# A change to a kernel

A Trainium2 kernel in Tile. Each change is traced through the code before it is run; then its result is given, and at the end why.

## The inputs

From the reference program:

~~~python
D_MODEL = 1024
BATCH = 1
SEQ = 1024
DEPTH = 1
D_FF = 2816
CONV_K = 4
CHUNK = 64
EPS = 1e-6
GDN_HEADS = 8
GDN_HEAD_DIM = 128
GDN_W = GDN_HEADS * GDN_HEAD_DIM
SSM_HEADS = 16
SSM_HEAD_DIM = 64
SSM_GROUPS = 2
SSM_STATE = 128
SSM_W = SSM_HEADS * SSM_HEAD_DIM
SSM_BC_W = 2 * SSM_GROUPS * SSM_STATE
MIX_W = GDN_W + SSM_W
IN_W = 4 * GDN_W + 2 * GDN_HEADS + 2 * SSM_W + SSM_BC_W + SSM_HEADS
DT_MIN = 0.001
DT_MAX = 0.1
A_MIN = 1.0
A_MAX = 16.0
kernel_name = "hybrid_gdn_mamba2_macaron"
_drawn_inputs = setup_inputs
def setup_inputs(seed: int = 0) -> dict:
    key = jax.random.key(seed)
    ks = jax.random.split(key, 23)
    f32 = jnp.float32
    def dense(k, shape, fan_in):
        return jax.random.normal(k, shape, f32) * (fan_in ** -0.5)
    def gain(k, shape):
        return 1.0 + 0.02 * jax.random.normal(k, shape, f32)
    def dt_bias(k, n):
        dt = jnp.exp(jax.random.uniform(k, (DEPTH, n), f32, math.log(DT_MIN), math.log(DT_MAX)))
        return dt + jnp.log(-jnp.expm1(-dt))
    def a_log(k, n):
        return jnp.log(jax.random.uniform(k, (DEPTH, n), f32, A_MIN, A_MAX))
    return {
        "x": jax.random.normal(ks[0], (BATCH, SEQ, D_MODEL), f32),
        "ffn1_norm": gain(ks[1], (DEPTH, D_MODEL)),
        "ffn1_w_gate": dense(ks[2], (DEPTH, D_MODEL, D_FF), D_MODEL),
        "ffn1_w_up": dense(ks[3], (DEPTH, D_MODEL, D_FF), D_MODEL),
        "ffn1_w_down": dense(ks[4], (DEPTH, D_FF, D_MODEL), D_FF),
        "mix_norm": gain(ks[5], (DEPTH, D_MODEL)),
        "w_in": dense(ks[6], (DEPTH, D_MODEL, IN_W), D_MODEL),
        "gdn_conv_w": dense(ks[7], (DEPTH, CONV_K, 3 * GDN_W), CONV_K),
        "gdn_a_log": a_log(ks[8], GDN_HEADS),
        "gdn_dt_bias": dt_bias(ks[9], GDN_HEADS),
        "gdn_norm_w": gain(ks[10], (DEPTH, GDN_HEAD_DIM)),
        "ssm_conv_w": dense(ks[11], (DEPTH, CONV_K, SSM_W + SSM_BC_W), CONV_K),
        "ssm_conv_b": 0.02 * jax.random.normal(ks[12], (DEPTH, SSM_W + SSM_BC_W), f32),
        "ssm_a_log": a_log(ks[13], SSM_HEADS),
        "ssm_dt_bias": dt_bias(ks[14], SSM_HEADS),
        "ssm_d": 1.0 + 0.1 * jax.random.normal(ks[15], (DEPTH, SSM_HEADS), f32),
        "ssm_norm_w": gain(ks[16], (DEPTH, SSM_W)),
        "w_out": dense(ks[17], (DEPTH, MIX_W, D_MODEL), MIX_W),
        "ffn2_norm": gain(ks[18], (DEPTH, D_MODEL)),
        "ffn2_w_gate": dense(ks[19], (DEPTH, D_MODEL, D_FF), D_MODEL),
        "ffn2_w_up": dense(ks[20], (DEPTH, D_MODEL, D_FF), D_MODEL),
        "ffn2_w_down": dense(ks[21], (DEPTH, D_FF, D_MODEL), D_FF),
        "final_norm": gain(ks[22], (D_MODEL,)),
    }
def setup_inputs(seed=0):
    import zlib
    import numpy as np
    out = dict(_drawn_inputs(seed))
    spreads = {}
    factors = {'ffn1_norm': 5.068,
     'mix_norm': 2.769,
     'gdn_norm_w': 53.665,
     'ssm_conv_b': 19.326,
     'ssm_norm_w': 119.6,
     'ffn2_norm': 28.744,
     'final_norm': 22.579,
     'ssm_d': 39.44}
    for name, (base, spread) in spreads.items():
        noise = np.random.default_rng([zlib.crc32(name.encode()), seed]).standard_normal(out[name].shape)
        drawn = base * np.exp(spread * noise) if base else spread * noise
        out[name] = jnp.asarray(drawn.astype(out[name].dtype))
    for name, factor in factors.items():
        out[name] = (out[name] * factor).astype(out[name].dtype)
    return out
~~~

## The kernel

This version passes the check below. Parts that the changes do not touch are left out, as marked.

~~~python
from contextlib import ExitStack, nullcontext
import numpy as np
import concourse.bacc as bacc
import concourse.bass as bass
import concourse.tile as tile
from concourse import bass_utils, mybir
from concourse._compat import with_exitstack
from concourse.masks import make_identity
F32 = mybir.dt.float32
F32R = mybir.dt.float32r
I32 = mybir.dt.int32
BF16 = mybir.dt.bfloat16
AF = mybir.ActivationFunctionType
ALU = mybir.AluOpType
AX = mybir.AxisListType
PSUM = bass.MemoryType.PSUM
DRAM = bass.MemoryType.DRAM
P = 128
L = 1024
D = 1024
NB = L // P
NK = D // P
D_FF = 2816
NF2 = D_FF // 256
EPS = 1e-6
GH = 8
SH = 16
NG = GH + SH
DOWN_STEPS = [(i, min(2, NF2 - i)) for i in range(0, NF2, 2)]
COL_Q, COL_K, COL_V, COL_GZ = 0, 1024, 2048, 3072
COL_BA = 4096
COL_SZ = 4112
COL_XS = 5136
COL_B = 6160
COL_C = 6416
COL_DT = 6672
NEG = -1.0e30
@with_exitstack
def kernel_body(
    ctx: ExitStack, tc: tile.TileContext,
    x, ffn1_norm, ffn1_w_gate, ffn1_w_up, ffn1_w_down, mix_norm, w_in,
    gdn_conv_w, gdn_a_log, gdn_dt_bias, gdn_norm_w,
    ssm_conv_w, ssm_conv_b, ssm_a_log, ssm_dt_bias, ssm_d, ssm_norm_w, w_out,
    ffn2_norm, ffn2_w_gate, ffn2_w_up, ffn2_w_down, final_norm, out,
):
    nc = tc.nc
    V, A, G, T = nc.vector, nc.scalar, nc.gpsimd, nc.tensor
    ps = ctx.enter_context(tc.tile_pool(name="ps", bufs=1, space=PSUM))
    dram = ctx.enter_context(tc.tile_pool(name="dram", bufs=1, space=DRAM))
    const = ctx.enter_context(tc.tile_pool(name="const", bufs=1))
    wp = ctx.enter_context(tc.tile_pool(name="wp", bufs=2))
    ha = ctx.enter_context(tc.tile_pool(name="ha", bufs=1, reuse_waits="tile"))
    PS_BUFS = {"pj": 3, "mx": 2, "sc": 2, "oo": 1}
    def psum(tag):
        return ps.tile([P, 512], F32, name="ps_" + tag, tag=tag, bufs=PS_BUFS[tag])
    x_v = x[0].rearrange("(b p) d -> p b d", p=P)
    out_v = out[0].rearrange("(b p) d -> p b d", p=P)
    x_scr = dram.tile([P, NB, D], F32, name="x_scr")
    z_scr = [dram.tile([P, L], F32, name=f"z_scr{i}") for i in range(GH)]
# ... lines 60 to 66 stand in the diff
    ident = const.tile([P, P], F32, name="ident")
    make_identity(nc, ident)
    triu = const.tile([P, P], F32, name="triu")
    G.memset(triu, 1.0)
    G.affine_select(out=triu, in_=triu, compare_op=ALU.is_ge, fill=0.0, base=0,
                    pattern=[[1, P]], channel_multiplier=-1)
    ones = const.tile([P, P], F32, name="ones")
    G.memset(ones, 1.0)
    cols = const.tile([P, 96 + 48 + 12 + 9 + 24], F32, name="cols")
    cw_g = cols[:, 0:96].rearrange("p (t c) -> p t c", t=4)
    cw_s = cols[:, 96:144].rearrange("p (t c) -> p t c", t=4)
    cb_s = cols[:, 144:156]
    nw = cols[:, 156:165]
    nrm = [cols[:, 165 + 8 * i:173 + 8 * i] for i in range(3)]
    def load_cols(pool):
        st = pool.tile([96, P], F32, name="colst", tag="q")
        st2 = pool.tile([93, P], F32, name="colst2", tag="q")
        G.dma_start(out=st, in_=gdn_conv_w[0].rearrange("t (c p) -> (t c) p", p=P))
        G.dma_start(out=st2[0:48], in_=ssm_conv_w[0].rearrange("t (c p) -> (t c) p", p=P))
        G.dma_start(out=st2[48:60], in_=ssm_conv_b[0].rearrange("(c p) -> c p", p=P))
        G.dma_start(out=st2[60:61], in_=gdn_norm_w)
        G.dma_start(out=st2[61:69], in_=ssm_norm_w[0].rearrange("(c p) -> c p", p=P))
        for i, w in enumerate((ffn1_norm, mix_norm, ffn2_norm)):
            G.dma_start(out=st2[69 + 8 * i:77 + 8 * i], in_=w[0].rearrange("(c p) -> c p", p=P))
        pc = psum("mx")
        T.transpose(pc[:, 0:96], st, ident[0:96, 0:96])
        last = T.transpose(pc[:, 96:189], st2, ident[0:93, 0:93])
        return last, V.tensor_copy(cols, pc[:, 0:189])
    def rsqrt_into(pool, y, v, tag):
        n = v.shape[1]
        V.tensor_scalar(out=y.bitcast(I32), in0=v.bitcast(I32), scalar1=-0.5,
                        scalar2=1597463007.0, op0=ALU.mult, op1=ALU.add)
        t = pool.tile([P, n], F32, name="rs_t", tag=tag)
        for _ in range(3):
            V.scalar_tensor_tensor(out=t, in0=y, scalar=-0.5, in1=v, op0=ALU.mult, op1=ALU.mult)
            V.tensor_tensor(out=t, in0=t, in1=y, op=ALU.mult)
            V.scalar_tensor_tensor(out=y, in0=t, scalar=1.5, in1=y, op0=ALU.add, op1=ALU.mult)
    def mm3(o, wh, wl, mh, ml, first, last):
        T.matmul(o, lhsT=wh, rhs=mh, start=first, stop=False)
        T.matmul(o, lhsT=wh, rhs=ml, start=False, stop=False)
        return T.matmul(o, lhsT=wl, rhs=mh, start=False, stop=last)
    def wsplit(pool, st, tag):
        sh = list(st.shape)
        hi = pool.tile(sh, F32R, name="whi" + tag, tag="whi" + tag)
        lo = pool.tile(sh, F32R, name="wlo" + tag, tag="wlo" + tag)
        for j in range(2):
            if sh[1] < NK:
                n = sh[1] // 2
                sl = (slice(None), slice(j * n, (j + 1) * n))
            else:
                sl = (slice(None), slice(None), slice(j * P, (j + 1) * P))
            A.copy(out=hi[sl], in_=st[sl])
            V.tensor_tensor(out=lo[sl], in0=st[sl], in1=hi[sl].bitcast(F32), op=ALU.subtract)
        return hi, lo
    def load_cols_w(w, c0, c1=None):
        st = wp.tile([P, NK, 256], F32, name="wst", tag="wst")
        wv = w.rearrange("(k p) c -> p k c", p=P)
        if c1 is None:
            nc.sync.dma_start(out=st, in_=wv[:, :, c0:c0 + 256])
        else:
            nc.sync.dma_start(out=st[:, :, 0:P], in_=wv[:, :, c0:c0 + P])
            nc.sync.dma_start(out=st[:, :, P:2 * P], in_=wv[:, :, c1:c1 + P])
        return wsplit(wp, st, "")
    def load_rows_w(pool, w, r0, tag):
        st = wp.tile([P, 2, D], F32, name="wst", tag="wst")
        nc.sync.dma_start(out=st, in_=w[r0:r0 + 256].rearrange("(c p) d -> p c d", p=P))
        return wsplit(pool, st, tag)
    def blocks(pool, name):
        t = [pool.tile([P, D], F32, name=name, tag=f"x{b}") for b in range(NB)]
        return t
    def rms_stats(pool, xt, b0, nb, junk):
        ss = pool.tile([P, nb], F32, name="ss")
        for i in range(nb):
            A.activation(out=junk, in_=xt[b0 + i], func=AF.Square, accum_out=ss[:, i:i + 1])
        v = pool.tile([P, nb], F32, name="ssv")
        V.tensor_scalar(out=v, in0=ss, scalar1=1.0 / D, scalar2=EPS, op0=ALU.mult, op1=ALU.add)
        r = pool.tile([P, nb], F32, name="rstd")
        rsqrt_into(pool, r, v, "rst")
        return r
    def normalise(half, pool, xt, tags=None, jtag=None):
# ... lines 147 to 164 left out
    def normalise_pairs(pool, xt, jtag):
        junk = ha.tile([P, 2, D], BF16, name="junk2", tag=jtag)
        sums = [pool.tile([P, 2], F32, name="ss") for _ in range(2)]
# ... lines 168 to 245 left out
    A_GROUPS = ((3, 2, 1, 5), (4, 7, 6))
# ... lines 247 to 278 left out
        prod(H, bank, st, m, True)
        if t is not None:
            A.copy(out=t, in_=bank)
            st[f"m{m}"] = t
    def first_products(pool, H, ops):
        for st in ops:
            open_bank(H, st, "c21", 2, pool.tile([P, 512], F32, name="m2f"))
            prod(H, st["c21"], st, 4, False)
        for st in ops:
            open_bank(H, st, "c12", 3, pool.tile([P, 512], F32, name="m3", tag="q"))
    def gate_up_all(pool, H, w_gate, w_up, scr, raws, ops, last, work, tail, side):
        todo = [(p, w) for p in range(NF2) for w in (w_gate, w_up)]
        loads = todo[4:]
        def wtile(gate, name):
            return work.tile([P, 512], F32, name=name, tag="sg" if gate else "mu", bufs=8 if gate else 3)
        def next_load():
            raws.pop(0)
            if loads:
                pn, wn = loads.pop(0)
                raws.append(a_load(wn, pn))
        for c, m in (("c22", 6), ("c11", 7)):
            for j, st in enumerate(ops):
                open_bank(H, st, c, m, wtile(True, f"m{m}"), ("pj", "oo")[j])
            if m == 6:
                for st in ops:
                    prod(H, st["c12"], st, 5, False)
        s12, s21 = (wtile(True, name) for name in ("sg12", "sg21"))
        nxt = [{}]
        def gated(o, bank, j):
            if j == 0:
                return A.activation(out=o, in_=bank, func=AF.Silu)
            return V.tensor_tensor(out=o, in0=bank, in1=o, op=ALU.mult)
        with tc.issue_after(last[0].ins), tc.issue_after(last[1].ins):
            for j, st in enumerate(ops):
                q, pp = st["m3"], st["m2"]
                V.tensor_tensor(out=q, in0=q, in1=pp, op=ALU.subtract)
                V.tensor_tensor(out=pp, in0=st["c21"], in1=q, op=ALU.add)
                V.tensor_tensor(out=pp, in0=pp, in1=st["c12"], op=ALU.subtract)
                if j == 0:
                    gated(s12, st["c12"], 0)
                    silu = gated(s21, st["c21"], 0)
                    grp = a_ops(pool, *((raws[0], m, nxt[0]) for m in A_GROUPS[0]))
        with tc.issue_after(silu.ins), tc.issue_after(grp[0].ins), tc.issue_after(grp[1].ins):
            grp = a_ops(pool, *((raws[0], m, nxt[0]) for m in A_GROUPS[1]))
        next_load()
        with tc.issue_after(grp[1].ins):
            gated(s12, ops[1]["c12"], 1)
            gated(s21, ops[1]["c21"], 1)
            for st in ops:
                V.tensor_tensor(out=st["m2"], in0=st["m7"], in1=st["m2"], op=ALU.add)
                V.tensor_tensor(out=st["m6"], in0=st["m6"], in1=st["m3"], op=ALU.add)
        for st in ops:
            open_bank(H, st, "c1", 1, None, "sc")
        def first_hid(after):
            with tc.issue_after(after[1].ins):
                for j, st in enumerate(ops):
                    pp, r = st["m2"], st["m6"]
                    V.tensor_tensor(out=pp, in0=st["c1"], in1=pp, op=ALU.add)
                    V.tensor_tensor(out=r, in0=st["c1"], in1=r, op=ALU.add)
                    if j == 0:
                        A.activation(out=pp, in_=pp, func=AF.Silu)
                        A.activation(out=r, in_=r, func=AF.Silu)
                        s11, s22 = pp, r
                V.tensor_tensor(out=s11, in0=pp, in1=s11, op=ALU.mult)
                V.tensor_tensor(out=s22, in0=r, in1=s22, op=ALU.mult)
                hid_store(work, scr, 0, s12, s22, s11, s21)
        sg = None
        for i, (p, w) in enumerate(todo):
            if i < 2:
                continue
            gate = w is w_gate
            st = nxt.pop(0)
            if i + 1 < len(todo):
                nxt.append({})
            def prep(grp):
                if nxt:
                    made = a_ops(pool, *((raws[0], m, nxt[0]) for m in A_GROUPS[grp]))
                    if i == 2 and grp == 0:
                        first_hid(made)
                    with ExitStack() as pins:
# ... lines 359 to 365 stand in the diff
                if raws and grp == 1:
                    next_load()
            def wt(name):
                return wtile(gate, name)
            open_bank(H, st, "c12", 3, pool.tile([P, 512], F32, name="m3", tag="q"))
            open_bank(H, st, "c21", 2, wt("m2"))
            open_bank(H, st, "c11", 1, wt("m1"))
            q, pp, r = st["m3"], st["m2"], st["m1"]
            V.tensor_tensor(out=q, in0=q, in1=pp, op=ALU.subtract)
            V.tensor_tensor(out=r, in0=r, in1=q, op=ALU.add)
            prod(H, st["c12"], st, 5, False)
            prep(0)
            prod(H, st["c21"], st, 4, False)
            V.tensor_tensor(out=pp, in0=st["c21"], in1=q, op=ALU.add)
            V.tensor_tensor(out=pp, in0=pp, in1=st["c12"], op=ALU.subtract)
            if gate:
                s12, s21 = wt("sg12"), wt("sg21")
                A.activation(out=s12, in_=st["c12"], func=AF.Silu)
                A.activation(out=s21, in_=st["c21"], func=AF.Silu)
            else:
                s11, s12, s21, s22 = sg
                V.tensor_tensor(out=s12, in0=st["c12"], in1=s12, op=ALU.mult)
                V.tensor_tensor(out=s21, in0=st["c21"], in1=s21, op=ALU.mult)
            prod(H, st["c11"], st, 7, False)
            V.tensor_tensor(out=pp, in0=st["c11"], in1=pp, op=ALU.add)
            open_bank(H, st, "c22", 6, None)
            prep(1)
            V.tensor_tensor(out=r, in0=st["c22"], in1=r, op=ALU.add)
            if gate:
                A.activation(out=pp, in_=pp, func=AF.Silu)
                A.activation(out=r, in_=r, func=AF.Silu)
                sg = pp, s12, s21, r
            else:
                V.tensor_tensor(out=s11, in0=pp, in1=s11, op=ALU.mult)
                V.tensor_tensor(out=s22, in0=r, in1=s22, op=ALU.mult)
                hid_store(work, scr, p, s12, s22, s11, s21)
    HID_OPS = {1: (0, 3, ALU.add), 2: (2, 3, ALU.add), 3: (0,), 4: (3,), 5: (0, 1, ALU.add),
               6: (2, 0, ALU.subtract), 7: (1, 3, ALU.subtract)}
    W_OPS = {1: (0, 3, ALU.add), 2: (0,), 3: (1, 3, ALU.subtract), 4: (2, 0, ALU.subtract), 5: (3,),
             6: (0, 1, ALU.add), 7: (2, 3, ALU.add)}
    DOWN_ORDER = (3, 2, 5, 4, 1, 6, 7)
    BANKS_A, BANKS_B = ("pj", "pj", "pj", "oo"), ("sc", "sc", "mx", "mx")
    def hid_store(work, scr, p, *blk):
        for m in DOWN_ORDER:
            x, *y = HID_OPS[m]
            t = blk[x]
            if y:
                t = work.tile([P, 512], F32, name="hs", tag="hs", bufs=5)
                V.tensor_tensor(out=t, in0=blk[x], in1=blk[y[0]], op=y[1])
            i = p - p % 2
            nc.sync.dma_start(out=scr[m, i][:, p - i], in_=t)
    class Down:
        def __init__(self, w_down, scr, tail):
            self.tail = tail
            self.wv = w_down.rearrange("(p j r) d -> r j p d", j=2, r=P)
            self.scr = scr
            self.todo = [(m, i, n) for m in DOWN_ORDER for i, n in DOWN_STEPS]
            self.ready, self.cnt = [], 0
            self.keep = {}
            self.side = iter(())
        def block(self, m, blk, i, n, raw):
            first, tags = {0: (2, ("h3", "h4", "h5")), 3: (3, ("h0", "h1", "h2"))}.get(blk, (None, None))
            if first is None or m == 7:
                t = raw[:, 0:n]
            else:
                if m == first and i % 4 == 0:
                    self.keep[blk, i // 4] = ha.tile([P, 2, 2, 512], F32, name=f"keep{blk}", tag=tags[i // 4])
                t = self.keep[blk, i // 4][:, i % 4 // 2, 0:n]
                if m != first:
                    return t
# ... lines 436 to 442 stand in the diff
            m, i, n = self.todo.pop(0)
            c, self.cnt = self.cnt, self.cnt + 1
            raw = wp.tile([P, 2, 2, 512], F32, name="wst", tag="wst")
            x, *y = W_OPS[m]
            src = self.block(m, x, i, n, raw[:, 0])
            other = self.block(m, y[0], i, n, raw[:, 1]) if y else None
            hraw = hbp[0].tile([P, 2, 512], F32, name="hraw", tag=f"b{3 + c % 3}")
            nc.sync.dma_start(out=hraw[:, 0:n], in_=self.scr[m, i])
            if y:
                V.tensor_tensor(out=raw[:, 0, 0:n], in0=src, in1=other, op=y[1])
                src = raw[:, 0, 0:n]
            w = wp.tile([P, 2, 2, 512], F32R, name="wd", tag=("whi", "wlo")[c % 2])
            th = "b3" if self.tail > 3 and not self.todo else f"b{c % 3}"
            h = hbp[0].tile([P, 2, 2, 512], F32R, name="hid", tag=th)
            split(h[:, 0, 0:n], h[:, 1, 0:n], hraw[:, 0:n])
            self.last = split2(w[:, 0, 0:n], w[:, 1, 0:n], src)
            self.ready.append((h, w, n))
    def down_all(dtmp, xt, x_src, dn, before_last, first_done, early, done):
        def temps(name, pool, tags):
            ts = [pool.tile([P, 2, 512], F32, name=name, tag=tag) for tag in tags]
            return [ts[i // 2][:, i % 2] for i in range(4)]
        def product(bank, h, w, n, i, first, last):
            bs = slice(i * P, (i + 1) * P)
            for k in range(n):
                hh, hl, wh, wl = h[:, 0, k, bs], h[:, 1, k, bs], w[:, 0, k], w[:, 1, k]
                T.matmul(bank, lhsT=hh, rhs=wh, start=first and k == 0, stop=False, skip_group_check=True)
                T.matmul(bank, lhsT=hh, rhs=wl, start=False, stop=False, skip_group_check=True)
                m = T.matmul(bank, lhsT=hl, rhs=wh, start=False, stop=last and k == n - 1, skip_group_check=True)
            return m
        def acc(o, bank, other=None, scale=0.5):
            V.scalar_tensor_tensor(out=o, in0=bank, scalar=scale, in1=o if other is None else other,
                                   op0=ALU.mult, op1=ALU.add)
        def half(ts):
            return [xt[4 - 4 * (ts // 2) + i][:, ts % 2 * 512:(ts % 2 + 1) * 512] for i in range(4)]
        x11, x12, x21, x22 = (half(ts) for ts in range(4))
        fresh = {3: "A", 2: "B", 1: "A", 6: "B"}
        cur = {}
        end = len(DOWN_STEPS) - 1
        for m in DOWN_ORDER:
            if m == 2:
                for b in range(NB):
                    nc.sync.dma_start(out=xt[b], in_=x_src[:, b])
            if m in fresh:
                cur[fresh[m]] = [psum(t) for t in (BANKS_A if fresh[m] == "A" else BANKS_B)]
            banks = cur["A" if m in (3, 5, 1, 7) else "B"]
            steps = []
            for s, (_, n) in enumerate(DOWN_STEPS):
                h, w, _ = dn.ready.pop(0)
                dn.prep()
                if m == 7 and not dn.todo and before_last:
                    before_last.pop()()
                steps.append((h, w, n, s))
                if m == 7 and end - dn.tail < s < end:
                    continue
                for i in range(4):
                    with tc.issue_after(mm.ins) if i and len(steps) > 1 else nullcontext():
                        for h, w, n, z in steps:
                            mm = product(banks[i], h, w, n, i, m in fresh and z == 0, z == end)
                    if m == 7 and s == end:
                        acc(x11[i], banks[i])
                        done(i)
                steps = []
            if m == 3:
                m3 = temps("m3", dtmp, ("m0", "m1"))
                for i in range(4):
                    A.mul(out=m3[i], in_=banks[i], mul=0.5)
            elif m == 2:
                m2 = temps("m2", ha, ("h6", "h7"))
                for i in range(4):
                    A.mul(out=m2[i], in_=banks[i], mul=0.5)
                    V.tensor_tensor(out=m3[i], in0=m3[i], in1=m2[i], op=ALU.subtract)
            elif m == 5:
                for i in range(4):
                    acc(m2[i], banks[i], m3[i], -0.5)
                    acc(x12[i], banks[i])
                    V.tensor_tensor(out=x11[i], in0=x11[i], in1=m2[i], op=ALU.add)
                    V.tensor_tensor(out=x22[i], in0=x22[i], in1=m3[i], op=ALU.add)
            elif m == 4:
                for i in range(4):
                    acc(x11[i], banks[i])
                    acc(x21[i], banks[i])
            elif m == 1:
                for i in range(4):
                    acc(x22[i], banks[i])
            elif m == 6:
                for i in range(4):
                    acc(x22[i], banks[i])
                first_done()
                for i in range(4):
                    early(i)
    win = w_in[0]
    w_seq = []
    for un in range(4):
        if un % 2 == 0:
# ... lines 537 to 543 stand in the diff
    def prefetch():
        if w_seq:
            w_ready.append(load_cols_w(win, *w_seq.pop(0)))
    def next_w():
# ... lines 548 to 554 stand in the diff
        for c in chunks:
            raw = raws.tile([P, 2, NK, P], F32, name="wraw")
            for j, c0 in enumerate(((COL_K, COL_Q), (COL_V, COL_GZ))[c % 2]):
                nc.sync.dma_start(out=raw[:, j], in_=win_v[:, :, c0 + (c // 2 + NESTED) * P:c0 + (c // 2 + NESTED + 1) * P])
            a11, a12, a21, a22 = (raw[:, j, 4 * i:4 * i + 4].rearrange("p k c -> p (k c)")
                                  for j in range(2) for i in range(2))
            def unit(m, src):
                parts = [raws.part(dt) for dt in (F32R, F32R)]
                split(*parts, src)
                for i, t in enumerate(parts):
                    nc.sync.dma_start(out=wu_scr[c][:, IN_ORDER.index(m), i], in_=t.bitcast(F32))
            def summed(x, y, op):
                t = raws.tmp.tile([P, 512], F32, name="wsum", tag="m2f")
                V.tensor_tensor(out=t, in0=x, in1=y, op=op)
                return t
            yield
            unit(1, a11)
            yield
            unit(2, a12)
            yield
            unit(4, a22)
            s1 = summed(a21, a22, ALU.add)
            yield
            unit(5, s1)
            yield
            s2 = summed(s1, a11, ALU.subtract)
            unit(6, s2)
            yield
            unit(3, summed(a12, s2, ALU.subtract))
            yield
            unit(7, summed(a11, a21, ALU.subtract))
    class RawPool:
        def __init__(self, pool, tmp, parts):
            self.pool, self.tmp, self.parts = pool, tmp, parts
        def tile(self, shape, dt, name):
            return self.pool.tile(shape, dt, name=name)
        def part(self, dt):
            if self.parts:
                return self.pool.tile([P, 512], dt, name="wunit", bufs=4)
            return self.tmp.tile([P, 512], dt, name="wunit", tag="q")
    gates_w = []
    def load_gates_w():
        gw = wp.tile([P, NK, 64], F32R, name="gw", tag="wst")
        gates_w.append(gw)
        st = wp.tile([P, NK, 32], F32, name="gst", tag="wst")
        wv = win.rearrange("(k p) c -> p k c", p=P)
        nc.sync.dma_start(out=st[:, :, 0:16], in_=wv[:, :, COL_BA:COL_BA + 16])
        nc.sync.dma_start(out=st[:, :, 16:32], in_=wv[:, :, COL_DT:COL_DT + 16])
        A.copy(out=gw[:, :, 0:32], in_=st)
        V.tensor_tensor(out=gw[:, :, 32:64], in0=st, in1=gw[:, :, 0:32].bitcast(F32), op=ALU.subtract)
    def ffn_pools(c):
        hbp[:] = [c.enter_context(tc.tile_pool(name="hb", bufs=1, reuse_waits="tile"))]
        return c.enter_context(tc.tile_pool(name="np", bufs=1, reuse_waits="tile"))
    class NormPool:
        def __init__(self, pool):
            self.pool = pool
        def tile(self, shape, dt, name, tag=None, bufs=None):
            tag = tag or name
            return self.pool.tile(shape, dt, name=name, tag=tag, bufs=bufs or (4 if tag == "q" else 2))
    def start_rest(pool, H, w_gate, w_up, raws, ops):
        def f(n):
            if n == 0:
                first_products(pool, H, ops)
            a_start(pool, raws, ops, 2 + n)
            if n == 1:
                raws[:] = [a_load(w, 1) for w in (w_gate, w_up)]
        return f
    def gate_up_phase(n, npool, H, w_gate, w_up, w_down, raws, ops, last):
        dn = Down(w_down, hid_scr[n], (2, 4)[n])
        with tc.tile_pool(name=f"work{n}", bufs=1, side="right", reuse_waits="tile") as work:
            with tc.tile_pool(name=f"side{n}", bufs=1, reuse_waits="tile") as sp:
                side = win_units(RawPool(sp, npool, True), range(UP_CHUNKS)) if n == 0 else iter(())
                gate_up_all(npool, H, w_gate, w_up, hid_scr[n], raws, ops, last, work, [dn.prep, dn.prep], side)
                for _ in side:
                    pass
        return dn
    with ExitStack() as c1:
        npool = NormPool(ffn_pools(c1))
        H = {}
        with tc.tile_pool(name="x1", bufs=1, side="right", reuse_waits="tile") as xp, \
                tc.tile_pool(name="keep", bufs=1, side="right", reuse_waits="tile") as kp:
# ... lines 636 to 687 left out
        with tc.tile_pool(name="dtmp0", bufs=1, reuse_waits="tile") as dtmp, \
                tc.tile_pool(name="side", bufs=1, reuse_waits="tile") as sp:
            dn.side = win_units(RawPool(sp, npool, False), range(UP_CHUNKS, len(wu_scr)))
# ... lines 691 to 725 left out
    beta = gp.tile([P, NB, GH], F32, name="beta")
# ... lines 727 to 730 left out
    negeg = gp.tile([P, NB, GH], F32, name="negeg")
# ... lines 732 to 742 left out
    with tc.tile_pool(name="gtmp", bufs=1, side="right", reuse_waits="tile") as tp:
        bias = tp.tile([P, NG], F32, name="gbias")
        nc.sync.dma_start(out=bias[:, 0:GH], in_=gdn_dt_bias[0].partition_broadcast(P))
        nc.sync.dma_start(out=bias[:, GH:NG], in_=ssm_dt_bias[0].partition_broadcast(P))
        alog = tp.tile([P, NG], F32, name="alog")
        gw = gates_w[0]
        nc.sync.dma_start(out=alog[:, 0:GH], in_=gdn_a_log[0].partition_broadcast(P))
        nc.sync.dma_start(out=alog[:, GH:NG], in_=ssm_a_log[0].partition_broadcast(P))
# ... lines 751 to 770 left out
        e1 = tp.tile([P, NB, GH], F32, name="e1")
        A.activation(out=e1, in_=gt[:, :, 0:GH], func=AF.Exp, scale=-1.0)
# ... lines 773 to 775 left out
        V.tensor_tensor(out=av, in0=gt[:, :, GH:32],
# ... lines 777 to 793 left out
        V.tensor_copy(dtn, sp[:, :, GH:NG])
# ... lines 795 to 811 left out
        A.activation(out=negeg, in_=gc[:, :, 0:GH], func=AF.Exp)
        V.tensor_scalar(out=negeg, in0=negeg, scalar1=-1.0, scalar2=None, op0=ALU.mult)
        V.tensor_tensor(out=dxe, in0=dtn, in1=wend[:, :, GH:NG], op=ALU.mult)
# ... lines 815 to 824 left out
    def token_sums(pool, sq, dst):
# ... lines 826 to 831 left out
        scr = dram.tile([4, 256], F32, name="row_scr", bufs=2)
# ... lines 833 to 862 left out
    for un in range(4):
        grp = un // 2
        if un % 2 == 0:
            if grp > 0:
                wa = next_w()
                bt = gp.tile([P, L], F32, name="bt", tag="xst", bufs=2)
                conv_silu(s1, wa, 0, cw_s, 8 + grp, bt, bias=cb_s[:, 8 + grp:9 + grp])
            ct = s1.tile([P, L], F32, name="ct")
            conv_silu(s1, wa, 1, cw_s, 10 + grp, ct, bias=cb_s[:, 10 + grp:11 + grp])
# ... lines 872 to 912 left out
        def state():
# ... lines 914 to 919 left out
            else:
                for i in range(4):
                    hh = GH + 4 * un + i
# ... lines 923 to 926 left out
        def decays(b):
            md = s2p.tile([P, 4, 2, P], F32, name="md", bufs=4)
            bs2 = slice(b * P, (b + 2) * P)
            nc.sync.dma_start(out=md, in_=g_scr[GH + 4 * un:GH + 4 * un + 4, bs2]
# ... lines 931 to 936 left out
            for i in range(4):
                hh = GH + 4 * un + i
# ... lines 939 to 945 left out
        for b0 in range(0, NB, 4):
# ... lines 947 to 957 left out
            def inter(n, c, *heads):
                b, py, _, cte, _ = pairs[n]
# ... lines 960 to 966 left out
            with tc.issue_after(first.ins):
                inter(1, 1, 1, 2, 3)
                inter(1, 0, 0, 1, 2, 3)
                for b, py, md, _, _ in reversed(pairs):
# ... lines 971 to 975 left out
            for b, py, *_ in pairs:
# ... lines 977 to 989 left out
        if un % 2 == 1:
            sv = const.tile([P, NB], F32, name=f"sv{grp}")
            token_sums(s1, sq, sv)
            V.tensor_scalar(out=sv, in0=sv, scalar1=1.0 / 512.0, scalar2=EPS, op0=ALU.mult, op1=ALU.add)
            rg = const.tile([P, NB], F32, name=f"rg{grp}")
# ... lines 995 to 997 left out
    def out_load(grp):
        nat = natp.tile([P, NB, 256], F32, name="nat")
        nc.sync.dma_start(out=nat, in_=mix_scr[grp])
        zg = natp.tile([P, 2, L], F32, name="zg")
        for j in range(2):
            nc.sync.dma_start(out=zg[:, j], in_=z_scr[2 * grp + j])
# ... lines 1004 to 1061 left out
    def unit_load(s):
        if s < 7 * len(wu_scr):
            c, i = divmod(s, 7)
            u = slots[s % 4]
            nc.sync.dma_start(out=u.bitcast(F32), in_=wu_scr[c][:, i])
# ... lines 1067 to 1130 left out
    with ExitStack() as cg:
        g1 = cg.enter_context(tc.tile_pool(name="gdn1", bufs=1, reuse_waits="tile"))
        g2 = cg.enter_context(tc.tile_pool(name="gdn2", bufs=2, reuse_waits="tile"))
        def k_part(h, kt):
# ... lines 1135 to 1137 left out
            for half in range(2):
# ... lines 1139 to 1142 left out
                for i in range(4):
# ... lines 1144 to 1146 left out
                    if h == GH - 1:
# ... lines 1148 to 1164 left out
        for h in range(GH):
            hl = h % 2
            if h < GH - 1:
# ... lines 1168 to 1171 left out
            if h < NESTED:
# ... lines 1173 to 1176 left out
                if h == NESTED - 1:
# ... lines 1178 to 1188 left out
                if h == NESTED - 1:
                    other_token_tiles()
            else:
                if h == NESTED:
# ... lines 1193 to 1202 left out
                if h < GH - 1:
# ... lines 1204 to 1206 left out
                if h < GH - 1:
# ... lines 1208 to 1220 left out
            (G if h == GH - 1 else nc.sync).dma_start(out=z_scr[h], in_=zc)
            if h < NESTED:
# ... lines 1223 to 1225 left out
            for b0 in range(0, NB, 2):
                pg = psum("mx")
                b2 = slice(b0, b0 + 2)
                for i in range(2):
                    bs = slice((b0 + i) * P, (b0 + i + 1) * P)
                    with tc.issue_after(tile_end.ins) if h == GH - 1 else nullcontext():
# ... lines 1232 to 1241 left out
            if h == GH - 1:
                with tc.issue_after(moved[5].ins):
                    ready1 = group_prep(1)
            fs_u = dram.tile([4, NB, 32, 32], F32, name="fs_u", bufs=2)
# ... lines 1246 to 1267 left out
            fs_x = dram.tile([4, NB, 32, 32], F32, name="fs_x", bufs=2)
# ... lines 1269 to 1491 left out
    with tc.tile_pool(name="dtmp1", bufs=1, reuse_waits="tile") as dtmp:
# ... lines 1493 to 1512 left out
~~~

## The check

Each version is built for the chip and then run in the instruction-level simulator with its race detector on. The run must end, and the outputs must be finite and agree with the reference within bounds. A version can fail by a data race, a semaphore race, a deadlock, NaN or inf, wrong values, a read of memory that it has not written, or a refusal by the build. The simulator fills memory that was never written with NaN and refuses most reads of bytes that still belong to an earlier tile. Tile gives a tile its slot at its first write; tiles of one tag take their slots in the order in which the code first writes them, while other ready work may be reordered; a deadlock over slots is found when the kernel is built.

## Change 1, to the kernel above

~~~diff
--- before.py
+++ after.py
@@ -60,7 +60,7 @@
     hid_scr = [{(m, i): dram.tile([P, c, 512], F32, name=f"hid_scr{n}_{m}_{i}")
                 for m in range(1, 8) for i, c in DOWN_STEPS} for n in range(2)]
     g_scr = dram.tile([NG, L], F32, name="g_scr")
-    wu_scr = [dram.tile([P, 7, 2, 512], F32, name=f"wu_scr{i}") for i in range(2 * (GH - 4))]
+    wu_scr = [dram.tile([P, 7, 2, 512], F32, name=f"wu_scr{i}") for i in range(2 * (GH - 3))]
     t_scr = {m: dram.tile([P, 2, 4, 512], F32, name=f"t_scr{m}") for m in (4, 5, 6, 7)}
     mix_scr = [dram.tile([P, NB, 256], F32, name=f"mix_scr{i}") for i in range(4)]
     ssm_scr = [dram.tile([P, 2, L], F32, name=f"ssm_scr{i}") for i in range(4)]
@@ -359,7 +359,7 @@
                         if i == 4:
                             for e in made:
                                 pins.enter_context(tc.issue_after(e.ins))
-                        for _ in range(0 if i < 4 else 2 if grp and i % 3 == 1 else 1):
+                        for _ in range(0 if i < 4 else 1 + grp):
                             next(side, None)
                 elif tail:
                     tail.pop(0)()
@@ -436,7 +436,7 @@
             nc.sync.dma_start(out=t, in_=self.wv[:, blk // 2, i:i + n, blk % 2 * 512:(blk % 2 + 1) * 512])
             return t
         def prep(self):
-            if self.cnt % 2:
+            if self.cnt % 5 not in (0, 3):
                 next(self.side, None)
             if not self.todo:
                 return
@@ -537,7 +537,7 @@
             w_seq.append((COL_B + un // 2 * P, COL_C + un // 2 * P))
         w_seq.append((COL_XS + un * 256, None))
         w_seq.append((COL_SZ + un * 256, None))
-    for h in range(4):
+    for h in range(3):
         w_seq.append((COL_Q + h * P, COL_K + h * P))
         w_seq.append((COL_V + h * P, COL_GZ + h * P))
     w_ready = []
@@ -548,7 +548,7 @@
         w = w_ready.pop(0)
         prefetch()
         return w
-    NESTED, UP_CHUNKS = 4, 6
+    NESTED, UP_CHUNKS = 3, 7
     IN_ORDER = (1, 6, 2, 5, 7, 3, 4)
     win_v = win.rearrange("(k p) c -> p k c", p=P)
     def win_units(raws, chunks):
~~~

### Trace

1. The diff, hunk by hunk.
 - `wu_scr`: 8 to 10 DRAM tiles `[P, 7, 2, 512]`.
 - Gate/up side pacing: from `2 if grp and i % 3 == 1 else 1` to `1 + grp`. It touches `wraw`, `wunit` and tag `m2f`.
 - `Down.prep`: the side generator advances when `cnt % 5` is 1, 2 or 4, instead of on odd `cnt`. It touches tags `q`, `m2f` and pool `side`.
 - `w_seq`: heads 0..2, so two `load_cols_w` entries fewer.
 - `NESTED, UP_CHUNKS` become 3 and 7.

2. Do producer and consumer counts of `wu_scr` agree? Chunk c reads columns at head `c // 2 + NESTED`. c=0 gives head 3, c=5 head 5, c=9 head 7. The ten chunks cover heads 3..7, the largest slice ending at 8*128 = 1024, inside each section. `2 * (GH - 3)` is 10. `unit_load` stops at `7 * len(wu_scr)` = 70 and maps s=69 to chunk 9, unit 6. All indices are in bounds.

3. Is every chunk written? The generators cover `range(UP_CHUNKS)` = 0..6 and `range(UP_CHUNKS, len(wu_scr))` = 7..9. There is no gap or overlap. Chunk 7 opens the second range with an odd c; the pair is chosen by `c % 2`, giving V and GZ of head 6. Chunk 6 supplied K and Q of the same head.

4. Gate/up trips. Each chunk has seven yields, so n chunks need 7n+1 calls: 50 for seven. `todo` has 22 entries and `nxt` is non-empty for i=2..20. Side calls occur at i=4..20, 17 trips of three, giving 51. The 50th completes chunk 6 and the 51st returns the default `None`. The earlier pacing gave 40 calls against 43, the rest being drained by `for _ in side`. At i=4 the counts are 1 and 2 in both versions, so the pinned block is unchanged.

5. Could faster pacing strand a slot? `wraw` rotates on one slot: the next chunk's load follows `unit(7, summed(a11, a21...))` in code, so all readers precede it. `m2f` has two slots. s1 is read by unit 5 and by s2; the sum for unit 3 can take s1's slot, and the unit 7 sum s2's, after s2's last reads. The first `m2f` holders, `st["m2"]`, are consumed in `first_hid` at i=2, before i=4. `wunit` has four slots, two per unit, each read by its own store. The body of `a_ops` is left out; its tags are not guessed.

6. Does the down phase finish three chunks? 22 calls are needed. `DOWN_STEPS` has six entries, so `todo` has 42. The two tail preps use cnt 0 and 1 with the empty `iter(())`. From cnt=2 the advancing values are 2,4,6,7,9,11,12,14,16,17,19,21,22,24,26,27,29,31,32,34,36,37: the 22nd is cnt 37. With two preps ahead, cnt 37 falls at pop 35, the last step of m=6, just before `first_done()`. Chunk 9 therefore ends before that callback.

7. What do the preps after `todo` is empty do? cnt stays 42, and 42 % 5 = 2 now calls `next`, where the old parity did not. The generator is exhausted and `next(self.side, None)` does nothing. For n=1, the initial side is the empty iterator. No store enters a closed pool on the printed path.

8. Slots in the down phase: `part` uses `q` (four slots), two per unit, stored at once. Advancing twice in consecutive preps fills four and waits for the first stores, which depend on nothing later. `hid` rotates over b0..b2 exactly as before.

9. Weight prefetch: for h below `NESTED` two `w_seq` entries exist per head, 6 instead of 8. `next_w` pops in the same order, and `prefetch` is guarded by `if w_seq`. Head branches print `h < NESTED`, `h == NESTED - 1` and `h == NESTED`, all by name. Their bodies are left out, including any use of `hl = h % 2` around the switch, now at odd h.

10. Operands: head 3 now takes the seven-product path with F32R hi/lo splits, already used for heads 4..7. Combining sums adds small rounding only. DRAM growth is two tiles of 28 KiB per partition row, and no SBUF shape grows.

11. The riskiest new access is the read of chunks 8 and 9 from `wu_scr`. It is closed by `if self.cnt % 5 not in (0, 3)`, which supplies the needed 22 calls by cnt 37. No printed fault remains; the unseen switch at h=3 leaves some slot-deadlock risk. The forecast is a pass.

Verdict before the run: it passes the check (chance of passing: 81 in 100).

### Result

The version passed the check. It also gave the right result on a Trainium2 chip.

## Why change 1 passed

A near version produced NaN or inf:

~~~text
NonfiniteError: wu_scr8_171 has 131072 nan elements, 100%
~~~

From that version to this one:

~~~diff
--- before.py
+++ after.py
@@ -360,5 +360,5 @@
                             for e in made:
                                 pins.enter_context(tc.issue_after(e.ins))
-                        for _ in range(0 if i < 4 else 2 if grp and i % 3 else 1):
+                        for _ in range(0 if i < 4 else 1 + grp):
                             next(side, None)
                 elif tail:
@@ -437,5 +437,5 @@
             return t
         def prep(self):
-            if self.cnt % 2:
+            if self.cnt % 5 not in (0, 3):
                 next(self.side, None)
             if not self.todo:
@@ -549,5 +549,5 @@
         prefetch()
         return w
-    NESTED, UP_CHUNKS = 3, 6
+    NESTED, UP_CHUNKS = 3, 7
     IN_ORDER = (1, 6, 2, 5, 7, 3, 4)
     win_v = win.rearrange("(k p) c -> p k c", p=P)
~~~

The risk was unfinished production of `wu_scr`. Side chunks are written by a generator that `next(self.side, None)` in `Down.prep` steps, and no printed line drains `dn.side`. The rule comes from the code: n chunks need 7n+1 calls, since each chunk has seven yields and the last `unit(7, ...)` follows the seventh.

The near version has `NESTED, UP_CHUNKS = 3, 6`, leaving chunks 6 to 9 to the down phase: 29 calls. `if self.cnt % 2` gives 20, at cnt 3 to 41. The 15th call finishes chunk 7 and opens chunk 8; calls 16 to 20 store units 1, 2, 4, 5 and 6. Units 7 and 3 of chunk 8, and all of chunk 9, stay unwritten. In `IN_ORDER` unit 7 is the first missing one that a load reaches. One unit is 128 x 2 x 512 = 131072 elements, which matches the message about `wu_scr8` at 100%.

Here `UP_CHUNKS` is 7, so three chunks remain: 22 calls. `if self.cnt % 5 not in (0, 3)` offers 24 from cnt 2 to 41, and the 22nd is cnt 37. By count, both lines are needed: 20 calls miss 22, and 26 (the 24 and two more at cnt 42) miss 29 (neither mix was run). The earlier passing kernel left two chunks, 15 calls against 20.

The trace in hindsight. The forecast was right. Step 6 decided it, comparing 22 needed calls with the advancing cnt values and placing the 22nd at cnt 37, before `first_done()`. Step 4 closed the up phase: 50 calls needed, 51 made, with `for _ in side` behind them. Step 9 rested on left-out head bodies and step 5 on the left-out `a_ops`; the pass settles the doubt about the switch at head 3 and slot deadlock at build time, and the chip run gave the right result.

To carry over. When a change moves chunks between generators that are advanced by a pacing condition, count the `next` calls each phase really makes against yields times chunks plus one, and check whether a drain loop follows. A phase without a printed drain leaves its last chunks unwritten if the count falls short.
